# A change to a kernel

A Trainium2 kernel in raw Bass. Each change is traced through the code before it is run; then its result is given, and at the end why.

## The inputs

From the reference program:

~~~python
D_MODEL = 1024
BATCH = 1
SEQ = 1024
DEPTH = 2
DEC_BATCH = 8
DEC_SEQ = 4
PAST_LEN = 512
PAGE_SIZE = 128
HEAD_DIM = 128
N_MIXERS = 2
DIL_GROUPS = ((128, 1), (512, 4), (2048, 16))
N_GROUPS = len(DIL_GROUPS)
HEADS_PER_GROUP = 4
N_HEADS_A = N_GROUPS * HEADS_PER_GROUP
WIDTH_A_QKV = N_HEADS_A * HEAD_DIM
WIDTH_A_OUT = HEADS_PER_GROUP * HEAD_DIM
N_MEM = 256
MEM_HEADS = 4
WIDTH_MEM = MEM_HEADS * HEAD_DIM
N_HEADS_B = 8
WIDTH_B = N_HEADS_B * HEAD_DIM
CONV_W = 4
CHUNK = 64
BRANCH_A = WIDTH_A_OUT + WIDTH_MEM
BRANCH_B = WIDTH_B + WIDTH_MEM
IN_A = 3 * WIDTH_A_QKV + WIDTH_MEM + BRANCH_A
IN_B = 3 * WIDTH_B + 2 * N_HEADS_B + WIDTH_MEM + BRANCH_B
N_LAYERS_A = (DEPTH + 1) // 2
N_LAYERS_B = DEPTH // 2
N_BUCKETS = 32
MAX_EXACT = N_BUCKETS // 2
MAX_DIST = 2048
EPS = 1e-6
NEG = -1e30
SCALE = HEAD_DIM ** -0.5
kernel_name = 'dilated_swa_gated_delta_hybrid_step'
_drawn_inputs = setup_inputs
def setup_inputs(seed: int = 0) -> dict:
    key = jax.random.key(seed)
    ks = iter(jax.random.split(key, 32))
    def nrm(shape, scale):
        return jax.random.normal(next(ks), shape, jnp.float32) * scale
    def win(g):
        return (N_LAYERS_A, DEC_BATCH, min(DIL_GROUPS[g][0], PAST_LEN), HEADS_PER_GROUP, HEAD_DIM)
    mem_shape = (DEPTH, DEC_BATCH, N_MEM, MEM_HEADS, HEAD_DIM)
    dt = jnp.exp(jax.random.uniform(next(ks), (N_LAYERS_B, N_HEADS_B), jnp.float32,
                                    math.log(1e-3), math.log(1e-1)))
    return {
        'x_prompt': nrm((BATCH, SEQ, D_MODEL), 1.0),
        'x_sample': nrm((DEC_BATCH, DEC_SEQ, D_MODEL), 1.0),
        'cache_win_k0': nrm(win(0), 1.0),
        'cache_win_v0': nrm(win(0), 1.0),
        'cache_win_k1': nrm(win(1), 1.0),
        'cache_win_v1': nrm(win(1), 1.0),
        'cache_win_k2': nrm(win(2), 1.0),
        'cache_win_v2': nrm(win(2), 1.0),
        'state_conv': nrm((N_LAYERS_B, DEC_BATCH, CONV_W - 1, 3 * WIDTH_B), 1.0),
        'state_delta': nrm((N_LAYERS_B, DEC_BATCH, N_HEADS_B, HEAD_DIM, HEAD_DIM), 0.1),
        'cache_mem_k': nrm(mem_shape, 1.0),
        'cache_mem_v': nrm(mem_shape, 1.0),
        'mem_prompt': nrm((BATCH, N_MEM, D_MODEL), 1.0),
        'norm_w': 1.0 + nrm((DEPTH, D_MODEL), 0.02),
        'final_norm_w': 1.0 + nrm((D_MODEL,), 0.02),
        'rel_bias': nrm((N_BUCKETS, N_HEADS_A), 0.5),
        'w_in_a': nrm((N_LAYERS_A, D_MODEL, IN_A), D_MODEL ** -0.5),
        'w_out_a': nrm((N_LAYERS_A, BRANCH_A, D_MODEL), BRANCH_A ** -0.5),
        'w_in_b': nrm((N_LAYERS_B, D_MODEL, IN_B), D_MODEL ** -0.5),
        'conv_w': nrm((N_LAYERS_B, CONV_W, 3 * WIDTH_B), CONV_W ** -0.5),
        'a_log': jnp.log(jax.random.uniform(next(ks), (N_LAYERS_B, N_HEADS_B), jnp.float32, 1.0, 16.0)),
        'dt_bias': jnp.log(jnp.expm1(dt)),
        'o_norm_w': 1.0 + nrm((N_LAYERS_B, HEAD_DIM), 0.02),
        'w_out_b': nrm((N_LAYERS_B, BRANCH_B, D_MODEL), BRANCH_B ** -0.5),
        'w_mem_kv': nrm((DEPTH, D_MODEL, 2 * WIDTH_MEM), D_MODEL ** -0.5),
    }
def setup_inputs(seed=0):
    import zlib
    import numpy as np
    out = dict(_drawn_inputs(seed))
    spreads = {}
    factors = {}
    for name, (base, spread) in spreads.items():
        noise = np.random.default_rng([zlib.crc32(name.encode()), seed]).standard_normal(out[name].shape)
        drawn = base * np.exp(spread * noise) if base else spread * noise
        out[name] = jnp.asarray(drawn.astype(out[name].dtype))
    for name, factor in factors.items():
        out[name] = (out[name] * factor).astype(out[name].dtype)
    return out
~~~

## The kernel

This version passes the check below. Parts that the changes do not touch are left out, as marked.

~~~python
import itertools
import math
from contextlib import ExitStack
import numpy as np
import concourse.bass as bass
from concourse import mybir
from concourse.alu_op_type import AluOpType as ALU
F32 = mybir.dt.float32
ACT = mybir.ActivationFunctionType
AX = mybir.AxisListType.X
P = 128
D = 1024
KD = D // P
SEQ = 1024
NT = SEQ // P
NB, DT = 8, 4
# ... lines 17 to 23 left out
HB = 8
WB = HB * E
NMEM = 256
CW = 4
# ... lines 28 to 32 left out
PART = TOK // 3
# ... lines 34 to 36 left out
FIRST_LEVEL = 3
BASE = 1 << FIRST_LEVEL
# ... lines 39 to 51 left out
def shape_constants():
# ... lines 53 to 70 left out
    unit = j // DT == i // DT
    mats = [np.eye(P), j <= i, np.ones((P, P)),
# ... lines 73 to 84 left out
    mats = np.stack([np.asarray(m, np.float32) for m in mats], 1)
# ... lines 86 to 88 left out
(M_ID, M_CUM, M_ONE, M_GE, M_GT, M_LEV, M_BLOCK) = (0, 1, 2, 3, 4, 5, 7)
(M_SCUM, M_SONE, M_SGE, M_SGT, M_SBLK, M_HSEL) = range(M_BLOCK + 1, M_BLOCK + 7)
NMATS = M_HSEL + 1
# ... lines 92 to 94 left out
class Chain:
    def __init__(self, nc, eng, name):
        self.eng, self.sem, self.n = eng, nc.alloc_semaphore(name), 0
# ... lines 98 to 114 left out
def build(nc, ins, outs):
# ... lines 116 to 128 left out
    sb = nc.alloc_sbuf_tensor("arena", [P, size], F32)
# ... lines 130 to 140 left out
    mats = take(NMATS, P)
    mat = lambda m: mats[:, m, :]
# ... lines 143 to 184 left out
    qs, ks, vs = take(3, P), take(3, P), take(3, P)
# ... lines 186 to 200 left out
    def sem(name):
        phase_sems.append(nc.alloc_semaphore(name))
# ... lines 203 to 297 left out
    def tables_copied(pool):
        pool.wait_ge(tab_out, 32)
        pool.dma_start(toep, toep_rows.unsqueeze(1).to_broadcast([3 * H, P, 3 * P])).then_inc(tab_copied, 16)
    def sample_tables_in(pool):
        nc.gpsimd.memset(b2[:, :, :], NEG).then_inc(b2_set, 1)
        for h in range(H):
            pool.dma_start(bias_s[h * NS:(h + 1) * NS].rearrange("p g c -> p (g c)"),
                           sampb[h].unsqueeze(0).to_broadcast([NB, DT, 6 * P])).then_inc(tab_in, 16)
# ... lines 306 to 317 left out
    def _(sp):
        def x_load(n):
            sp.dma_start(xs[0:rows_in(n), n], load_in(n)).then_inc(x_in[n], 16)
        sp.dma_start(mats[:, 0:1, :], c_mats[:, 0:P].rearrange("p (m c) -> p m c", c=P)).then_inc(id_in, 16)
# ... lines 322 to 326 left out
        sp.dma_start(wb, norm_w[0].unsqueeze(0).to_broadcast([P, D])).then_inc(w_in, 16)
# ... lines 328 to 343 left out
        sp.dma_start(mats[:, 1:, :], c_mats[:, P:].rearrange("p (m c) -> p m c", c=P)).then_inc(mats_in, 16)
# ... lines 345 to 551 left out
    upper = brT[:, 8:12, :].rearrange("p a b -> p (a b)")
# ... lines 553 to 570 left out
    m1_ev, m1_tr, m1_tev = (sem(f"mem1_{n}") for n in ("read", "turned", "turned_read"))
# ... lines 572 to 580 left out
    unit = lambda s, u: 8 * s + u
    NPROD = 7
# ... lines 583 to 587 left out
    def segments():
        out, at_ = {}, FIRST_TASKS * PER_TASK
        for s in range(NSTAGE):
# ... lines 591 to 596 left out
            first, over = at_, 8 if more else 7
# ... lines 598 to 608 left out
    def ended(seg, late=None):
        lo, hi = SEG[seg]
        return [divmod(x // KH, NPROD) for x in range(lo, hi)
                if x % KH == KH - 1 and (late is None or (x >= lo + 4) == late)]
# ... lines 613 to 690 left out
    def _(pe):
        def product(t, i, k):
# ... lines 693 to 695 left out
            left, right = ring.slots[:, x, :, :], ring.slots[:, x + 1, :, :]
# ... lines 697 to 776 left out
        def turn_probs(s, u):
# ... lines 778 to 783 left out
            cs = (0, 1) if wide(g, u) else (1,)
            turn(e, [(c, pr[:, x % 2, c * P:(c + 1) * P]) for c in cs])
        def values(s, u):
            g, x, h = s % 4, unit(s, u), s // 4
            e = EBASE[g] + 56 * h + ENT[g] - (8 if g < 3 else 12) + u
            cs = (0, 1) if wide(g, u) else (1,)
            pe.wait_ge(t_read, e + 1)
            after(pe, o_read, x)
            for c in cs:
                w = pT[:, x % 2, c * P:(c + 1) * P]
                if g == 3:
                    m = nc.tensor.matmul(oB[:, 0:P], mv[:, c, h * E:(h + 1) * E], w,
                                         start=c == cs[0], stop=c == 1)
                else:
                    m = nc.tensor.matmul(oB[:, 0:P], w, vtok[:, kprev(g, u) if c == 0 else u, :],
                                         start=c == cs[0], stop=c == 1)
            m.then_inc(pv_done, 1)
# ... lines 801 to 872 left out
    def _(act):
# ... lines 874 to 909 left out
        def exps(s, u):
            g, x = s % 4, unit(s, u)
            c = 0 if wide(g, u) else P
            act.wait_ge(mx_done, x + 1)
            if g == 3:
                nm, l = stat[:, u:u + 1], stat[:, 8 + u:9 + u]
                after(act, p_norm, 8 * (s // 4) + u - 7)
            else:
                o = ow if g else og[0]
                nm, l = o[:, u, E:E + 1], o[:, u, E + 1:E + 2]
            nc.scalar.activation(pr[:, x % 2, c:256], sS[:, x % 2, c:256], ACT.Exp, bias=nm,
                                 accum_out=l).then_inc(p_done, 1)
        for t, i in ALL_FIRST:
            evacuate(t, i)
        for s in range(NSTAGE):
# ... lines 925 to 927 left out
            for u in range(8):
                for e in ended((s, "u", u), False):
                    evacuate(*e)
                if unit(s, u) >= 2:
                    act.wait_ge(pv_done, unit(s, u) - 1)
# ... lines 933 to 951 left out
    def _(dve):
# ... lines 953 to 986 left out
        def turned(e, dst, w=256, lo=0):
            dve.wait_ge(t_done, e + 1)
            nc.vector.tensor_copy(dst, tB[e % 2][:, lo:lo + w]).then_inc(t_read, 1)
# ... lines 990 to 1108 left out
    def _(pool):
        own = Chain(nc, pool, "pool_a")
        def weight_sums(pair, ns):
            x = (B0 + 2 * pair) % RING
            left, right = ring.slots[:, x, :, :], ring.slots[:, x + 1, :, :]
            before = NPROD * (2 * pair - 1)
# ... lines 1115 to 1217 left out
    (zz, qz, ktd, nsd, nev, std, ssr, smx, sexp, sn, ptv, vd, oc, ob) = (
        sem(f"wa_{n}") for n in ("zeroed", "queries_spread", "turned", "new_scores", "new_read", "scores", "scores_read",
# ... lines 1220 to 1241 left out
    def _(sp):
# ... lines 1243 to 1264 left out
        sp.dma_start(ad[:, 0, :], a_log.to_broadcast([P, HB])).then_inc(gate_in, 16)
        sp.dma_start(ad[:, 1, :], dt_bias.to_broadcast([P, HB])).then_inc(gate_in, 16)
# ... lines 1267 to 1271 left out
    def _(pool):
# ... lines 1273 to 1283 left out
        pool.dma_start(wb, norm_w[1].unsqueeze(0).to_broadcast([P, D])).then_inc(w_in, 16)
# ... lines 1285 to 1301 left out
    def _(pe):
# ... lines 1303 to 1332 left out
        def values(a, i):
            b = bank[BS if a else BV]
            j = NTL[0] + NTL[1] + nth[(a, i)]
            cache_in(j)
            if not i:
                pe.wait_ge(ptv, (6, 8)[a])
                pe.wait_ge(ssr, a + 1)
                if not a:
                    for g in range(3):
                        nc.tensor.matmul(b[:, 0:P], pn[g], vn[g], start=g == 0, stop=False)
            for h in range(H):
                x = nc.tensor.matmul(b[h * NS:(h + 1) * NS, 0:P], own_rows(a, i, h), tile_cols(j, h),
                                     start=a == 1 and i == 0, stop=i == NTL[a] - 1)
            x.then_inc(vd, 1)
# ... lines 1347 to 1369 left out
        def sums_turned(a):
            pe.wait_ge(oc, a + 1)
            nc.tensor.transpose(turn_bank(("sum", a, 0))[:, 0:P], osum, ident).then_inc(ktd, 1)
# ... lines 1373 to 1501 left out
    def _(dve):
# ... lines 1503 to 1569 left out
        def sums(a):
            w = turns[("sum", a, 0)]
            dve.wait_ge(vd, nth[(a, NTL[a] - 1)] + 1)
            if a:
                dve.wait_ge(ktd, turns[("sum", 0, 0)] + 1)
# ... lines 1575 to 1631 left out
    xpad = take(3, SEQ + CW - 1)
    xpad_s = take(3, NB * (CW - 1 + DT))
    qkvT = take(2, 3, SEQ)
    AT_at = at[0]
    AT, MT = (take(NT, P) for _ in range(2))
    LT = take(4, P)
    small_at = at[0]
    take(4, P)
# ... lines 1640 to 1651 stand in the diff
    conv_t = take(NS).rearrange("p (b t) -> p b t", t=DT)
    o_sb = take(NT, P)
    t1, r_sb, vn = take(2, P), take(2, P), take(2, P)
    S = take(2, P)
    S_of = lambda h, c: S3[(NT * h + c) % 3]
    cst = take(24, NB * (CW - 1))
    cwT = take(CW, 24)
    NG = 66
    beta, lbeta, g_, gc, gl, eg, egl, ekd = (take(NG) for _ in range(8))
    eglu = take(64)
    hd = take(2, 8, NT)
# ... lines 1663 to 1669 left out
    kdec = mkT[:, 0:H, :].rearrange("p a b -> p (a b)").rearrange("p (c e) -> p c e", e=P)
    vb = mv[:, 0:2, :].rearrange("p a b -> p (a b)").rearrange("p (c e) -> p c e", e=P)
# ... lines 1672 to 1681 left out
        "parts", "parts_read", "mm", "read", "act", "sums", "conv_turned", "conv_in"))
    GR = ((0, 4), (4, 8))
    NPB = 9
    NWB = 5
    NG_ = 2 * HB
# ... lines 1687 to 1712 stand in the diff
                work.append((G - 2, "ot"))
            if G and s in RSLOT:
                work += [(G - 1, n) for n in r_names(G - 1, s)]
    work.append((NG_ - 1, "ot"))
    place, count, read_at = {}, {"act": 0, "dve": 0}, []
    for n, (g, name) in enumerate(work):
# ... lines 1719 to 1723 left out
     cvs, spread, base, tap) = (
# ... lines 1725 to 1731 left out
    def left(eng, g, name):
        n = place[(g, name)]
        eng.wait_ge(wk, n + 1)
        return bank[3 + n % NWB]
    def readout(eng, g, name):
        who, v = read_at[place[(g, name)]]
        eng.wait_ge(reads[who], v)
    col = lambda c, h: slice(c * HB + h, c * HB + h + 1)
    hcols = lambda v, h: v[:, h:64:HB]
    RQ, RK, LK, NC_, KD_, BI, RW, SO = range(8)
    def sides(v, k, b):
        return v.rearrange("p c (r two w) -> p c r two w", two=2, w=1 << k)[:, :, :, b, :]
    def quarter(i):
        return slice(32 * i, 32 * i + 32)
# ... lines 1746 to 1749 left out
    def side(v, k, b):
        return v.rearrange("p (r two w) -> p r two w", two=2, w=1 << k)[:, :, b, :]
    PER_HEAD = NPB * KD
    IN_B = 12
    units = [(h, j, k) for h in range(HB) for j in range(NPB) for k in range(KD)]
    units += [(HB, j, k) for j in range(IN_B) for k in range(KD)]
    AHEAD = 24
    NORM_AT = 64
# ... lines 1758 to 1760 left out
    starts = [PER_HEAD + AHEAD]
    for w in slots:
        starts.append(starts[-1] + sum(a + b for a, b in w))
    assert starts[-1] == len(units)
    def units_at(G, s, half=None):
        lo = starts[G] + sum(a + b for a, b in slots[G][:s])
        mid, hi = lo + slots[G][s][0], lo + sum(slots[G][s])
# ... lines 1768 to 1776 stand in the diff
    def _(sp):
        def state_away(h):
            readout(sp, 2 * h + 1, f"su{NT - 1}")
            sp.dma_start(p_delta[0, 0, h], S_of(h, NT)).then_inc(s_out, 16)
# ... lines 1781 to 1794 left out
    def _(pe):
        def unit(h, j, k):
            i, part_ = PIECES[j] if h < HB else (j // 3, j % 3)
            b = 3 * h + i
            if k == 0:
                if part_ == 0:
                    ring.wait(pe, B1 + b)
                if h or j >= 2 * NEARLY:
                    pe.wait_ge(pr_, NPB * h + j - 2)
            m = nc.tensor.matmul(bank[j % 3][:, 0:PART], ring.slots[:, (B1 + b) % RING, k, :], part_in(k, part_),
                                 start=k == 0, stop=k == KD - 1)
            if k == KD - 1:
                m.then_inc(pd if part_ < 2 else ring.used, 1)
# ... lines 1808 to 1830 left out
        def gate_sums():
# ... lines 1832 to 1836 left out
            nc.tensor.matmul(bank[6][:, 66:130], mat(M_ONE), unit_g, start=True, stop=True).then_inc(gm2, 1)
# ... lines 1838 to 1851 left out
        def to_tiles(g, name, mms):
            o = bank_free(g, name)
            for c, (rows, l, r) in enumerate(mms):
                for i, p0 in enumerate(range(*rows, 32)):
                    m = nc.tensor.matmul(o[p0:p0 + 32, c * P // 2:(c + 1) * P // 2], l[:, 32 * i:32 * i + 32], r,
                                         start=True, stop=True)
            m.then_inc(wk, 1)
        def to_blocks(g, name, mms):
            o = bank_free(g, name)
            for i, lo, l, r in mms:
                m = nc.tensor.matmul(o[quarter(i), lo:lo + r.free_size()], l, r, start=True, stop=True)
            m.then_inc(wk, 1)
# ... lines 1864 to 1875 left out
        def chunk_step(g, s):
# ... lines 1877 to 1879 left out
            c = GR[g % 2][0] + cl
            if x == "a" and c:
                readout(pe, g if cl else g - 1, f"su{c - 1}")
                to(g, f"ks{c}", [(ch(k_), S_of(g // 2, c))])
# ... lines 1884 to 1912 stand in the diff
                if x == "x":
                    if k == FIRST_LEVEL:
                        pe.wait_ge(mt0, G + 1)
# ... lines 1916 to 1927 stand in the diff
                    if k < LEVELS - 2:
                        to_blocks(G, f"zz{k}", [(i, 16 * n, X[k][q, n, :], side(MTd[q, n, :], k, 1))
                                                for n, i, q, _ in over] +
                                  [(i, P // 2 + 16 * n, MTd[q, n, :], side(X[k][q, n, :], k, 0))
                                   for n, i, q, _ in over])
                    elif k < LEVELS - 1:
                        to_blocks(G, f"zz{k}", [(i, 32 * n, MTd[q, n, :], X[k][q, n, :]) if i % 2 else
                                                (i, 32 * n, X[k][o, n, :], MTd[o, n, :]) for n, i, q, o in over])
# ... lines 1936 to 1940 left out
        for u in units[NEARLY * KD:(NEARLY + 1) * KD]:
            unit(*u)
        gate_fold()
        for u in units[(NEARLY + 1) * KD:(NEARLY + 3) * KD]:
            unit(*u)
        gate_sums()
        for u in units[(NEARLY + 3) * KD:NORM_AT]:
# ... lines 1948 to 1954 stand in the diff
                if G < NG_:
                    matrix_step(G, s)
                if s == AT_SS and G + 1 < NG_:
                    norms(G + 1)
                if s == AT_OT and G > 1:
                    outputs(G - 2)
                for u in units_at(G, s, 0):
                    unit(*u)
# ... lines 1963 to 1968 left out
    def _(act):
        def gate_piece(j):
# ... lines 1971 to 1975 left out
            if i == 2 and part_ == 0:
                act.wait_ge(cvd, 3 * NG_)
# ... lines 1978 to 1986 left out
        def piece(h, j):
            if h == HB:
                return gate_piece(j)
            i, part_ = PIECES[j]
            if part_ == 0 and h:
                act.wait_ge(cvd, 3 * (2 * h - 1) + i + 1)
                act.wait_ge(tails, 3 * (h - 1) + i + 1)
            if part_ < 2:
                early = not h and j < NEARLY
                if not early:
                    act.wait_ge(pd, 6 * h + j + 1 - NEARLY)
                nc.scalar.copy(xpad[:, i, 3 + part_ * PART:3 + (part_ + 1) * PART],
                               bank[EARLY + j if early else j % 3][:, 0:PART]).then_inc(pr_, 1)
            else:
                act.wait_ge(ring.used, B1 + 3 * h + i + 1)
                nc.scalar.copy(xpad[:, i, 3 + 2 * PART:3 + SEQ], bank[j % 3][:, 0:TAIL])
                nc.scalar.copy(xpad_s[:, i, :].rearrange("p (b w) -> p b w", w=7)[:, :, 3:7],
                               bank[j % 3][:, TAIL:PART].rearrange("p (b t) -> p b t", t=DT)).then_inc(pr_, 1)
        def silu(g, i):
            h, gr = g // 2, g % 2
            if gr:
                act.wait_ge(cvs, 3 * h + i + 1)
                nc.scalar.activation(sd[:, i, h * NS:(h + 1) * NS], sd[:, i, h * NS:(h + 1) * NS], ACT.Silu)
            act.wait_ge(cvd, 3 * g + i + 1)
            x = qkvT[:, h % 2, i, gr * 512:(gr + 1) * 512]
            nc.scalar.activation(x, x, ACT.Silu).then_inc(sild, 1)
# ... lines 2013 to 2021 left out
        def norm_logs(g):
            w = hd[:, g // 2 % 2, :, slice(*GR[g % 2])]
            act.wait_ge(hdv, 3 * g + 1)
# ... lines 2025 to 2029 left out
        def exps(G, name, buf, lo):
            readout(act, G, name)
            for n, c in enumerate(range(*GR[G % 2])):
                i = nc.scalar.activation(buf[:, lo + n, :], buf[:, lo + n, :], ACT.Exp,
                                         bias=hd[:, G // 2 % 2, BI, c:c + 1])
            i.then_inc(exd, 1)
        def chunk_step(g, s):
# ... lines 2037 to 2045 left out
            elif x == "c":
                if not cl:
                    act.wait_ge(hdv, 3 * g + 3)
# ... lines 2049 to 2070 left out
        silu(0, 0)
        silu(0, 1)
        for j in range(4, NPB):
            piece(0, j)
        act.wait_ge(ge, 3)
# ... lines 2076 to 2092 stand in the diff
                    if G + 1 < NG_:
                        norm_roots(G + 1)
                if G and s in RSLOT:
                    chunk_step(G - 1, s)
                if G == NG_ and s == 15:
                    out_roots(NG_ - 1)
                for u in ended(units_at(G, s)):
# ... lines 2100 to 2105 stand in the diff
                    first_tap(G + 2, TAP_AT[s])
    @block.vector
    def _(dve):
        own = Chain(nc, dve, "b_dve")
        stepped = [0]
        def conv(g, i, w):
            h, gr = g // 2, g % 2
            if w == 1 and g > 1:
                dve.wait_ge(tap, 3 * (g - 2) + i + 1)
            elif w:
                after(dve, cstep, stepped[0])
            else:
                dve.wait_ge(pr_, NPB * h + (2 * i + 2 if gr == 0 else 7 + i))
            cw = cwT[:, w, i * HB + h:i * HB + h + 1]
            src = xpad[:, i, gr * 512 + w:gr * 512 + w + 512]
            dst = qkvT[:, h % 2, i, gr * 512:(gr + 1) * 512]
            if w == 0:
                x = nc.vector.tensor_scalar(dst, src, cw, None, ALU.mult)
            else:
                x = nc.vector.scalar_tensor_tensor(out=dst, in0=src, scalar=cw, in1=dst, op0=ALU.mult, op1=ALU.add)
            if w == CW - 1:
                x.then_inc(cvd, 1)
            else:
                stepped[0] += 1
                x.then_inc(cstep, 1)
        wide4 = lambda v: v.unsqueeze(1).to_broadcast([P, 4, P])
        bk = lambda b: b[:, :].rearrange("p (c i) -> p c i", i=P)
        group = lambda g: (g // 2, slice(*GR[g % 2]))
        def norm_inverses(g):
            h, cs = group(g)
            w = hd[:, h % 2, RQ:RQ + 2, cs]
            readout(dve, g, "ss")
            nc.vector.reciprocal(w, w).then_inc(hdv, 1)
        def factors(g):
            h, cs = group(g)
# ... lines 2141 to 2143 left out
            dve.wait_ge(hdv, 3 * g + 1)
            nc.vector.tensor_tensor(w[:, BI:RW + 1, :], w[:, LK:LK + 1, :].to_broadcast([P, 2, 4]), both_of(to_logs),
                                    ALU.add).then_inc(hdv, 1)
            nc.vector.tensor_tensor(w[:, NC_:KD_ + 1, :], w[:, RK:RK + 1, :].to_broadcast([P, 2, 4]),
                                    both_of(to_roots), ALU.mult)
            nc.vector.tensor_scalar(w[:, RQ, :], w[:, RQ, :], SCALE, None, ALU.mult).then_inc(hdv, 1)
        def head_terms():
# ... lines 2151 to 2153 left out
            own(nc.vector.scalar_tensor_tensor(out=to_roots[:, 0, :], in0=beta[:, 0:64], scalar=-1.0, in1=eg[:, 0:64],
                                               op0=ALU.mult, op1=ALU.mult))
        def out_factors(g):
            h, cs = group(g)
            w = hd[:, h % 2, :, cs]
            dve.wait_ge(sqrt_o, g + 1)
            own(nc.vector.reciprocal(w[:, SO, :], w[:, SO, :]))
            nc.vector.tensor_tensor(w[:, SO, :], w[:, SO, :], w[:, RQ, :], ALU.mult).then_inc(fac, 1)
        def outputs(g):
# ... lines 2163 to 2195 stand in the diff
                b = left(dve, G, level_name(k, x))
                if x == "x" and k < LEVELS - 2:
                    if not G:
                        dve.wait_ge(xzero, k - FIRST_LEVEL + 2)
                    m = side(mats[:, M_BLOCK, 32 * (k - 1):32 * k], k, 0)
                    nc.vector.tensor_tensor(sides(X[k], k, 0),
                                            b[:, 0:64].rearrange("p (c r w) -> p c r w", c=4, w=1 << k),
                                            m.unsqueeze(1).to_broadcast([P, 4] + list(m.shape[1:])),
                                            ALU.mult).then_inc(rd_dve, 1)
                elif x == "x" and k < LEVELS - 1:
                    nc.vector.tensor_copy(flat(X[k]), b[:, 0:P]).then_inc(rd_dve, 1)
                elif x == "x":
                    nc.vector.tensor_copy(X_last[hi:P, :, :],
                                          b[hi:P, 0:256].rearrange("p (c w) -> p c w", c=4)).then_inc(rd_dve, 1)
                elif k < LEVELS - 2:
                    nc.vector.tensor_tensor(both(k), both(k),
                                            b[:, 0:P].rearrange("p (t r w) -> p t r w", t=2, w=1 << k),
                                            ALU.subtract).then_inc(rd_dve, 1)
                elif k < LEVELS - 1:
                    dve.wait_ge(spread, G + 1)
                    for i, v in ((1, M_half[quarter(1), :, quarter(0)]), (2, MT[quarter(2), cs, quarter(3)]),
                                 (0, MT[quarter(0), cs, quarter(1)])):
                        z = nc.vector.tensor_scalar(v, b[quarter(i), 0:P].rearrange("p (c e) -> p c e", c=4),
                                                    -1.0, None, ALU.mult)
                    z.then_inc(rd_dve, 1)
                else:
                    nc.vector.tensor_scalar(MT[0:hi, cs, hi:P], b[0:hi, 0:256].rearrange("p (c w) -> p c w", c=4),
                                            -1.0, None, ALU.mult).then_inc(rd_dve, 1)
        NBS = 5 + 2 * (BASE - 1)
        def base_rows(G):
            dve.wait_ge(base, NBS * G + 4)
# ... lines 2227 to 2237 stand in the diff
            nc.vector.tensor_tensor(t, rows_, m[:, :, :, j:j + 1].to_broadcast([P, 4, NBASE, j]), ALU.mult).then_inc(base, 1)
            dve.wait_ge(base, done + 1)
            nc.vector.tensor_tensor(m[:, :, :, 0:j], m[:, :, :, 0:j], t, ALU.subtract).then_inc(base, 1)
        def base_turned(G):
            dve.wait_ge(base, NBS * (G + 1))
            nc.vector.transpose(flat(MTd), flat(Md)).then_inc(mt0, 1)
        def chunk_step(g, s):
            h, w = g // 2, hd[:, g // 2 % 2]
            cl, x = RSLOT[s]
            c = GR[g % 2][0] + cl
            if x == "a" and c:
                b = left(dve, g, f"ks{c}")
                nc.vector.scalar_tensor_tensor(out=r_sb[:, c % 2, :], in0=b[:, 0:P], scalar=w[:, NC_, c:c + 1],
                                               in1=vb[:, c, :], op0=ALU.mult, op1=ALU.add).then_inc(rd_dve, 1)
            elif x == "c":
                b = left(dve, g, f"av{c}")
                if c:
                    readout(dve, g, f"qs{c}")
                    nc.vector.tensor_tensor(o_sb[:, c, :], b[:, 0:P], t1[:, c % 2, :], ALU.add).then_inc(rd_dve, 1)
                else:
                    nc.vector.tensor_copy(o_sb[:, c, :], b[:, 0:P]).then_inc(rd_dve, 1)
                b = left(dve, g, f"su{c}")
                if c:
                    if c == 2 and h:
                        dve.wait_ge(s_out, 16 * h)
                    nc.vector.scalar_tensor_tensor(out=S_of(h, c + 1), in0=S_of(h, c),
                                                   scalar=egl[:, col(c, h)], in1=b[:, 0:P], op0=ALU.mult,
                                                   op1=ALU.add).then_inc(rd_dve, 1)
                else:
                    nc.vector.tensor_copy(S_of(h, 1), b[:, 0:P]).then_inc(rd_dve, 1)
# ... lines 2268 to 2280 left out
        def gates():
# ... lines 2282 to 2303 left out
            for t in range(2):
                i = nc.vector.tensor_scalar(unit_g[:, 32 * t:32 * t + 32], mats[:, M_HSEL, 32:64],
                                            g_[:, 64 + t:65 + t], None, ALU.mult)
            i.then_inc(gev, 1)
        def gate_sums_read():
            dve.wait_ge(gm2, 1)
            own(nc.vector.tensor_copy(gc, bank[5][:, 0:66]))
            own(nc.vector.tensor_copy(gl, bank[6][:, 0:66]))
            own(nc.vector.tensor_copy(eglu, bank[6][:, 66:130]))
            nc.vector.tensor_tensor(ekd, gl, gc, ALU.subtract).then_inc(gev, 1)
# ... lines 2314 to 2330 stand in the diff
                    matrix_step(G, s)
                if s == AT_OT and G > 1:
                    outputs(G - 2)
                if G and s in RSLOT:
                    chunk_step(G - 1, s)
                if s == AT_INV:
                    if G > 1:
                        out_factors(G - 2)
                    if G + 1 < NG_:
# ... lines 2340 to 2353 stand in the diff
        outputs(NG_ - 1)
    @block.gpsimd
    def _(pool):
        own = Chain(nc, pool, "b_pool")
# ... lines 2358 to 2379 left out
        def squares(g, i):
            cs = slice(GR[g % 2][0] * P, GR[g % 2][1] * P)
# ... lines 2382 to 2386 left out
        def scale_outputs(g):
            cs = slice(*GR[g % 2])
# ... lines 2389 to 2399 left out
        nc.gpsimd.memset(xpad[:, :, 0:CW - 1], 0.0).then_inc(xzero, 1)
# ... lines 2401 to 2412 left out
        for G in range(NG_ + 1):
# ... lines 2414 to 2467 left out
    def _(pe):
        def piece(j):
            b, part_ = j // 3, j % 3
            if part_ == 0:
                ring.wait(pe, B2 + b)
            pe.wait_ge(pr_ if j < IN_B + 3 else pr2d, j - 2 + NPB * HB if j < IN_B + 3 else j - 2 - IN_B)
            for k in range(KD):
                m = nc.tensor.matmul(bank[part_][:, 0:PART], ring.slots[:, (B2 + b) % RING, k, :],
                                     part_in(k, part_), start=k == 0, stop=k == KD - 1)
            m.then_inc(p2 if part_ < 2 else ring.used, 1)
# ... lines 2478 to 2483 left out
        def values(x):
            s = x // 8
            pe.wait_ge(tr2, x + 1)
            after(pe, or2, x)
            for c in range(2):
                m = nc.tensor.matmul(bank[7][:, 0:P], mv[:, 2 + c, s * E:(s + 1) * E], pT2[:, x % 2, c * P:(c + 1) * P],
                                     start=c == 0, stop=c == 1)
            m.then_inc(pv2, 1)
# ... lines 2492 to 2524 left out
    def _(act):
        def piece(j):
# ... lines 2527 to 2533 left out
            cs = slice(part_ * PART, part_ * PART + n)
# ... lines 2535 to 2567 left out
    def _(dve):
# ... lines 2569 to 2579 left out
        def turned(s, u):
            x = 8 * s + u
            dve.wait_ge(tn2, x + 1)
            nc.vector.tensor_copy(pT2[:, x % 2, :], bank[5 + x % 2][:, 0:256]).then_inc(tr2, 1)
# ... lines 2584 to 2649 left out
    LTs, ATs, Ms, Xs, rs, vns, os_, t1s, KSr = (take(2, P) for _ in range(9))
# ... lines 2651 to 2682 left out
    (zz, zd, qz, qd, ktd, std, ssr, smx, sexp, sn, ptv, vd, oc, ob) = (
        sem(f"wb_{n}") for n in ("zeroed", "deltas_zeroed", "queries_spread", "deltas_spread", "turned", "scores", "scores_read", "max",
# ... lines 2685 to 2760 left out
    def _(pool):
# ... lines 2762 to 2772 left out
        pool.dma_start(wb, final_w.unsqueeze(0).to_broadcast([P, D])).then_inc(w_in, 16)
# ... lines 2774 to 2791 left out
    def _(pe):
# ... lines 2793 to 2899 left out
        def unit(u):
# ... lines 2901 to 2943 left out
        def sample_step(t):
# ... lines 2945 to 2959 left out
            elif kind == "sum":
                pe.wait_ge(oc, 1)
                nc.tensor.transpose(turn_bank(("sum", 0))[:, 0:P], osum, ident).then_inc(ktd, 1)
# ... lines 2963 to 3247 left out
~~~

## The check

Each version is built for the chip and then run in the instruction-level simulator with its race detector on. The run must end, and the outputs must be finite and agree with the reference within bounds. A version can fail by a data race, a semaphore race, a deadlock, NaN or inf, wrong values, a read of memory that it has not written, or a refusal by the build. The simulator fills memory that was never written with NaN and refuses most reads of bytes that still belong to an earlier tile.

## Change 1, to the kernel above

~~~diff
--- before.py
+++ after.py
@@ -1640,12 +1640,13 @@
     MTd, Md = (sb[:, small_at + o:small_at + o + P].rearrange("p (c e) -> p c e", e=32) for o in (0, P + 16))
     X = {k: upper[:, P * (k - 1):P * k].rearrange("p (c e) -> p c e", e=32) for k in range(FIRST_LEVEL, LEVELS - 1)}
     NBASE = 32 // BASE
-    picked = upper[:, 0:P].rearrange("p (c j b) -> p c j b", j=BASE, b=NBASE)
+    picked = upper[:, 0:4 * (BASE - 1) * NBASE].rearrange("p (c j b) -> p c j b", c=4, b=NBASE)
     below = upper[:, P:2 * P].rearrange("p (a x) -> p a x", x=BASE)
     qsq, ksq = (upper[:, 640 + 512 * i:1152 + 512 * i].rearrange("p (c e) -> p c e", e=P) for i in range(2))
     M_half = upper[:, 1664:1920].rearrange("p (c e) -> p c e", e=P // 2)
     X_last = upper[:, 1920:2176].rearrange("p (c e) -> p c e", e=P // 2)
-    spread_rows = upper[:, 2176:2176 + 4 * BASE * 32]
+    spread_rows = upper[:, 2176:2176 + 4 * (BASE - 1) * 32]
+    LTs = [LT, upper[:, 3072:3584].rearrange("p (c e) -> p c e", e=P)]
     to_logs, to_roots = (v.rearrange("p (t n) -> p t n", t=2)
                          for v in (upper[:, 3584:3584 + 128], sb[:, small_at + 384:small_at + 512]))
     junk_s, junk_p = take(P), take(1)
@@ -1687,26 +1688,33 @@
     RSLOT = {0: (0, "a"), 1: (0, "b"), 2: (0, "c"), 4: (1, "a"), 5: (1, "b"), 6: (1, "c"),
              8: (2, "a"), 9: (2, "b"), 10: (2, "c"), 12: (3, "a"), 13: (3, "b"), 14: (3, "c")}
     SLOTS = range(16)
-    PREP = {0: ("rl", "ra"), 1: ("kk", "qk"), 10: ("kt",), 11: ("vt",)}
-    LEVEL_SLOTS = {(3, "x"): 6, (3, "z"): 7, (4, "x"): 8, (4, "z"): 9, (5, "x"): 12, (5, "z"): 13, (6, "x"): 14, (6, "z"): 15}
-    BASE_STEPS = {2: 2, 3: 2, 4: 2, 5: 1}
-    BASE_END = max(BASE_STEPS)
-    AT_SS, AT_ROOTS, AT_INV, AT_LOGS, AT_FACTORS, AT_OT = 3, 4, 5, 6, 7, 9
+    PREP = {6: ("kt",), 9: ("ra", "rl"), 11: ("qk", "kk"), 15: ("vt",)}
+    NEXT = ("rl", "kk")
+    LEVEL_SLOTS = {(3, "x"): 4, (3, "z"): 5, (4, "x"): 6, (4, "z"): 7, (5, "x"): 10, (5, "z"): 12, (6, "x"): 13, (6, "z"): 14}
+    AT_ROWS = 13
+    STEPS_BEFORE = {14: 1, 15: 1}
+    STEPS = {0: 1, 1: 2, 2: 1, 3: 1}
+    EARLY_STEPS = sum(STEPS_BEFORE.values())
+    AT_EXPS = 9
+    AT_SS, AT_ROOTS, AT_INV, AT_LOGS, AT_FACTORS, AT_OT = 3, 4, 5, 6, 7, 8
     level_in = {s: level for level, s in LEVEL_SLOTS.items()}
     def level_name(k, x):
         return f"x{k}" if x == "x" else f"zz{k}" if k < LEVELS - 1 else f"zt{k}"
-    def p_names(s):
-        return PREP.get(s, ()) + ((level_name(*level_in[s]),) if s in level_in else ())
+    def p_names(G, s):
+        names = [(G + (n in NEXT), n) for n in PREP.get(s, ())]
+        if s in level_in:
+            names.append((G, level_name(*level_in[s])))
+        return [(g, n) for g, n in names if g < NG_]
     def r_names(g, s):
         cl, x = RSLOT[s]
         c = GR[g % 2][0] + cl
         return {"a": (f"ks{c}", f"qs{c}") if c else (), "b": (f"tr{c}",), "c": (f"av{c}", f"su{c}")}[x]
     reader_of = lambda n: "act" if n == "ss" or n[:2] in ("qs", "tr") else "dve"
-    work = [(0, "ss")]
+    work = [(0, "ss"), (0, "rl"), (0, "kk")]
     for G in range(NG_ + 1):
         for s in SLOTS:
             if G < NG_:
-                work += [(G, n) for n in p_names(s)]
+                work += p_names(G, s)
             if s == AT_SS and G + 1 < NG_:
                 work.append((G + 1, "ss"))
             if s == AT_OT and G > 1:
@@ -1768,9 +1776,9 @@
         return units[lo if half != 1 else mid:mid if half == 0 else hi]
     def ended(us):
         return [(h, j) for h, j, k in us if k == KD - 1]
-    TAP_AT = {3: 0, 8: 1, 11: 2}
-    conv_at = {4: (0, 1), 5: (0, 2), 7: (0, 3), 9: (1, 1), 11: (1, 2), 12: (1, 3), 13: (2, 1), 14: (2, 2), 15: (2, 3)}
-    silu_at = {7: 0, 12: 1, 15: 2}
+    TAP_AT = {0: 0, 4: 1, 11: 2}
+    conv_at = {1: (0, 1), 3: (0, 2), 4: (0, 3), 5: (1, 1), 7: (1, 2), 8: (1, 3), 12: (2, 1), 14: (2, 2), 15: (2, 3)}
+    silu_at = {12: 0, 13: 1}
     layer_b = ExitStack()
     block = layer_b.enter_context(nc.Block())
     @block.sync
@@ -1884,29 +1892,35 @@
                 to(g, f"qs{c}", [(ch(q), S_of(g // 2, c))])
             elif x == "b":
                 readout(pe, g, f"zt{LEVELS - 1}")
-                if c:
-                    readout(pe, g, f"ks{c}")
+                readout(pe, g, f"ks{c}" if c else "vt")
                 to(g, f"tr{c}", [(MT[:, c, :], r_sb[:, c % 2, :] if c else vb[:, c, :])])
             elif x == "c":
                 readout(pe, g, f"tr{c}")
                 to(g, f"av{c}", [(AT[:, c, :], vn[:, c % 2, :])])
                 to(g, f"su{c}", [(kdec[:, c, :], vn[:, c % 2, :])])
-        def matrix_step(G, s):
+        def turned(G, name):
             h, cs = G // 2, range(*GR[G % 2])
             q, k_, v = (qkvT[:, h % 2, i, :] for i in range(3))
             ch = lambda t, c: t[:, c * P:(c + 1) * P]
-            if s == 0:
+            if name == "rl":
                 pe.wait_ge(hdv, 3 * G + 2)
                 to(G, "rl", [(hd[:, h % 2, RW, c:c + 1].to_broadcast([P, P]), None) for c in cs])
+            elif name == "ra":
                 to(G, "ra", [(gc[:, col(c, h)].to_broadcast([P, P]), None) for c in cs])
-            elif s == 1:
+            elif name == "kk":
                 pe.wait_ge(sild, 3 * (G + 1))
                 to(G, "kk", [(ch(k_, c), ch(k_, c)) for c in cs])
+            elif name == "qk":
                 to(G, "qk", [(ch(k_, c), ch(q, c)) for c in cs])
-            if "kt" in PREP.get(s, ()):
+            elif name == "kt":
                 to(G, "kt", [(ch(k_, c), None) for c in cs])
-            if "vt" in PREP.get(s, ()):
+            elif name == "vt":
                 to(G, "vt", [(ch(v, c), None) for c in cs])
+        def matrix_step(G, s):
+            cs, lt = range(*GR[G % 2]), LTs[G % 2]
+            for g, name in p_names(G, s):
+                if name in PREP.get(s, ()):
+                    turned(g, name)
             if s in level_in:
                 k, x = level_in[s]
                 over = [(n, i, quarter(i), quarter(i ^ 1)) for n in range(4) for i in range(4)]
@@ -1916,12 +1930,12 @@
                     else:
                         readout(pe, G, f"zz{k - 1}")
                     if k < LEVELS - 2:
-                        to_blocks(G, f"x{k}", [(i, 16 * n, LT[q, n, q], side(Md[q, n, :], k, 0))
+                        to_blocks(G, f"x{k}", [(i, 16 * n, lt[q, n, q], side(Md[q, n, :], k, 0))
                                                for n, i, q, _ in over])
                     elif k < LEVELS - 1:
-                        to_blocks(G, f"x{k}", [(i, 32 * n, LT[o, n, q], Md[o, n, :]) for n, i, q, o in over])
+                        to_blocks(G, f"x{k}", [(i, 32 * n, lt[o, n, q], Md[o, n, :]) for n, i, q, o in over])
                     else:
-                        to_tiles(G, f"x{k}", [((P // 2, P), LT[0:P // 2, n, P // 2:P], M_half[0:P // 2, n, :])
+                        to_tiles(G, f"x{k}", [((P // 2, P), lt[0:P // 2, n, P // 2:P], M_half[0:P // 2, n, :])
                                               for n in range(4)])
                 else:
                     readout(pe, G, f"x{k}")
@@ -1948,7 +1962,13 @@
             unit(*u)
         pe.wait_ge(gev, 3)
         norms(0)
-        for u in units[NORM_AT:PER_HEAD + AHEAD]:
+        for u in units[NORM_AT:PER_HEAD + KD]:
+            unit(*u)
+        turned(0, "rl")
+        for u in units[PER_HEAD + KD:PER_HEAD + 2 * KD]:
+            unit(*u)
+        turned(0, "kk")
+        for u in units[PER_HEAD + 2 * KD:PER_HEAD + AHEAD]:
             unit(*u)
         for G in range(NG_ + 1):
             for s in SLOTS:
@@ -2076,17 +2096,21 @@
         norm_roots(0)
         norm_logs(0)
         silu(0, 2)
-        for i in range(3):
-            silu(1, i)
-        for u in ended(units[PER_HEAD:PER_HEAD + AHEAD]):
-            piece(*u)
+        first, second, third = ended(units[PER_HEAD:PER_HEAD + AHEAD])
+        piece(*first)
+        silu(1, 0)
+        exps(0, "rl", LT, 0)
+        piece(*second)
+        silu(1, 1)
+        silu(1, 2)
+        piece(*third)
         for G in range(NG_ + 1):
             for s in SLOTS:
                 if G < NG_:
-                    if s == 0:
-                        exps(G, "rl", LT, 0)
-                    elif s == 1:
+                    if s == AT_EXPS:
                         exps(G, "ra", AT, GR[G % 2][0])
+                        if G + 1 < NG_:
+                            exps(G + 1, "rl", LTs[(G + 1) % 2], 0)
                 if s == AT_ROOTS:
                     if G > 1:
                         out_roots(G - 2)
@@ -2100,6 +2124,8 @@
                     piece(*u)
                 if s == AT_LOGS and G + 1 < NG_:
                     norm_logs(G + 1)
+                if 0 < G < NG_ - 1 and s == 0:
+                    silu(G + 1, 2)
                 if G + 2 < NG_ and s in silu_at:
                     silu(G + 2, silu_at[s])
                 if G + 2 < NG_ and s in TAP_AT:
@@ -2163,33 +2189,40 @@
             b = left(dve, g, "ot")
             nc.vector.tensor_scalar(brT[:, g // 2, g % 2 * 512:(g % 2 + 1) * 512], b[:, :], onw, None,
                                     ALU.mult).then_inc(rd_dve, 1)
+        def turned(G, name):
+            h, cs = group(G)
+            lt, factors_of = LTs[G % 2], hd[:, h % 2]
+            b = left(dve, G, name)
+            if name == "rl":
+                nc.vector.tensor_tensor(lt, bk(b), wide4(mat(M_GT)), ALU.add).then_inc(rd_dve, 1)
+            elif name == "ra":
+                nc.vector.tensor_tensor(AT[:, cs, :], bk(b), wide4(mat(M_GE)), ALU.add).then_inc(rd_dve, 1)
+            elif name == "kk":
+                dve.wait_ge(exd, 2 * G + 1)
+                nc.vector.tensor_tensor(lt, lt, bk(b), ALU.mult).then_inc(rd_dve, 1)
+            elif name == "qk":
+                dve.wait_ge(exd, 2 * G + 2)
+                nc.vector.tensor_tensor(AT[:, cs, :], AT[:, cs, :], bk(b), ALU.mult).then_inc(rd_dve, 1)
+            elif name == "kt":
+                dve.wait_ge(hdv, 3 * G + 3)
+                nc.vector.tensor_tensor(kdec[:, cs, :], bk(b), factors_of[:, KD_, cs].unsqueeze(2)
+                                        .to_broadcast([P, 4, P]), ALU.mult).then_inc(rd_dve, 1)
+            elif name == "vt":
+                nc.vector.tensor_tensor(vb[:, cs, :], bk(b), hcols(beta, h)[:, cs].unsqueeze(2)
+                                        .to_broadcast([P, 4, P]), ALU.mult).then_inc(rd_dve, 1)
+        def choose_blocks(G):
+            readout(dve, G, "kk")
+            for i in range(4):
+                q = quarter(i)
+                nc.vector.tensor_tensor(picked[q].rearrange("p c j b -> p c b j"),
+                                        LTs[G % 2][q, :, q].rearrange("p c (b j) -> p c b j", j=BASE)[:, :, :, 1:],
+                                        mats[q, M_HSEL, 4:4 + NBASE].unsqueeze(1).unsqueeze(3)
+                                        .to_broadcast([32, 4, NBASE, BASE - 1]), ALU.mult).then_inc(base, 1)
         def matrix_step(G, s):
             h, cs = group(G)
-            w = hd[:, h % 2]
-            if s == 0:
-                for name, buf, m in (("rl", LT[:, :, :], M_GT), ("ra", AT[:, cs, :], M_GE)):
-                    b = left(dve, G, name)
-                    nc.vector.tensor_tensor(buf, bk(b), wide4(mat(m)), ALU.add).then_inc(rd_dve, 1)
-            elif s == 1:
-                for t, (name, buf) in enumerate((("kk", LT[:, :, :]), ("qk", AT[:, cs, :]))):
-                    dve.wait_ge(exd, 2 * G + t + 1)
-                    b = left(dve, G, name)
-                    nc.vector.tensor_tensor(buf, buf, bk(b), ALU.mult).then_inc(rd_dve, 1)
-                    if t == 0:
-                        readout(dve, G, "kk")
-                        for i in range(4):
-                            q = quarter(i)
-                            nc.vector.tensor_tensor(picked[q].rearrange("p c j b -> p c b j"),
-                                                    LT[q, :, q].rearrange("p c (b j) -> p c b j", j=BASE),
-                                                    mats[q, M_HSEL, 4:4 + NBASE].unsqueeze(1).unsqueeze(3)
-                                                    .to_broadcast([32, 4, NBASE, BASE]), ALU.mult).then_inc(base, 1)
-            for name, buf, f in (("kt", kdec, w[:, KD_, cs]), ("vt", vb, hcols(beta, h)[:, cs])):
+            for g, name in p_names(G, s):
                 if name in PREP.get(s, ()):
-                    b = left(dve, G, name)
-                    if name == "kt":
-                        dve.wait_ge(hdv, 3 * G + 3)
-                    nc.vector.tensor_tensor(buf[:, cs, :], bk(b), f.unsqueeze(2).to_broadcast([P, 4, P]),
-                                            ALU.mult).then_inc(rd_dve, 1)
+                    turned(g, name)
             if s in level_in:
                 k, x = level_in[s]
                 hi = P // 2
@@ -2227,11 +2260,11 @@
             nc.vector.tensor_copy(Md, mats[:, M_HSEL, 64:96].unsqueeze(1).to_broadcast([P, 4, 32]))
             nc.vector.transpose(spread_rows.rearrange("p (a b e) -> p a b e", b=NBASE, e=BASE),
                                 picked.rearrange("p c j b -> p (c j) b").unsqueeze(3)
-                                .to_broadcast([P, 4 * BASE, NBASE, BASE])).then_inc(base, 1)
+                                .to_broadcast([P, 4 * (BASE - 1), NBASE, BASE])).then_inc(base, 1)
         def base_step(G, n):
             j = BASE - 1 - n
             done = NBS * G + 5 + 2 * n
-            rows_ = spread_rows.rearrange("p (c j b e) -> p c j b e", c=4, j=BASE, b=NBASE)[:, :, j, :, 0:j]
+            rows_ = spread_rows.rearrange("p (c j b e) -> p c j b e", c=4, b=NBASE, e=BASE)[:, :, j - 1, :, 0:j]
             m = Md.rearrange("p c (b e) -> p c b e", e=BASE)
             t = below.rearrange("p (c b) x -> p c b x", c=4)[:, :, :, 0:j]
             dve.wait_ge(base, done)
@@ -2314,17 +2347,27 @@
         gate_rows_read()
         gates()
         dve.wait_ge(xzero, 1)
-        for g in range(2):
-            for i in range(3):
-                for w in range(CW):
-                    conv(g, i, w)
-                if (g, i) == (0, 0):
-                    gate_sums_read()
-                if (g, i) == (0, 2):
-                    norm_inverses(0)
+        for i in range(3):
+            for w in range(CW):
+                conv(0, i, w)
+            if not i:
+                gate_sums_read()
+        norm_inverses(0)
+        for w in range(CW):
+            conv(1, 0, w)
         dve.wait_ge(ge, 3)
         head_terms()
         factors(0)
+        turned(0, "rl")
+        for w in range(CW):
+            conv(1, 1, w)
+        turned(0, "kk")
+        choose_blocks(0)
+        for w in range(CW):
+            conv(1, 2, w)
+        base_rows(0)
+        for n in range(EARLY_STEPS):
+            base_step(0, n)
         for G in range(NG_ + 1):
             for s in SLOTS:
                 if G < NG_:
@@ -2340,14 +2383,21 @@
                         norm_inverses(G + 1)
                 if s == AT_FACTORS and G + 1 < NG_:
                     factors(G + 1)
-                if G < NG_ and s in BASE_STEPS:
-                    before = sum(n for t, n in BASE_STEPS.items() if t < s)
-                    if not before:
-                        base_rows(G)
-                    for n in range(before, before + BASE_STEPS[s]):
+                if G < NG_ and s in STEPS:
+                    first = EARLY_STEPS + sum(n for t, n in STEPS.items() if t < s)
+                    for n in range(first, first + STEPS[s]):
                         base_step(G, n)
-                    if s == BASE_END:
+                    if first + STEPS[s] == BASE - 1:
                         base_turned(G)
+                if G + 1 < NG_:
+                    if s == AT_ROWS - 2:
+                        choose_blocks(G + 1)
+                    elif s == AT_ROWS:
+                        base_rows(G + 1)
+                    elif s in STEPS_BEFORE:
+                        first = sum(n for t, n in STEPS_BEFORE.items() if t < s)
+                        for n in range(first, first + STEPS_BEFORE[s]):
+                            base_step(G + 1, n)
                 if G + 2 < NG_ and s in conv_at:
                     conv(G + 2, *conv_at[s])
         out_factors(NG_ - 1)
~~~

### Trace

1. The hunks, in order.
   - Layout: `picked` shrinks to 112 columns and `spread_rows` to 896. `LTs` adds a second LT at `upper[:, 3072:3584]`.
   - Schedule: `PREP`, `NEXT`, `LEVEL_SLOTS`, the base-step tables, `AT_EXPS` and `AT_OT` change. `p_names` now returns pairs, and `work` starts with ss, rl, kk of group 0.
   - `TAP_AT`, `conv_at` and `silu_at` move.
   - PE: step "b" waits on vt when c is 0. A new `turned` appears, and the level matmuls use `lt`. The prologue issues rl and kk.
   - ACT: silu, piece and exps are reordered in the prologue. Exps move to slot 9, and the third silu moves to slot 0 of the next iteration.
   - DVE: `turned` and `choose_blocks` are split out, seven picked columns replace eight, and the prologue and base steps are pipelined.

2. Layout. X[3..5] occupies 256:640, qsq and ksq 640:1664, M_half 1664:1920, X_last 1920:2176. `spread_rows` is 4*7*32 = 896, so it ends at 3072. LTs[1] runs 3072:3584 and to_logs starts at 3584. `picked` is 0:112 and `below` 128:256. No printed view overlaps. Whether a left-out view uses 3200:3584 cannot be seen. A later `LTs, ATs, ... = (take(2, P)...` rebinds the name in the sample phase. `zz` and `block` are rebound between phases too, so layer B would need to be emitted before that line; its closing line is left out.

3. Picked columns. The source `[:, :, :, 1:]` is [32,4,4,7], as are the permuted output and the mask. All three operands start on quarter q. The transpose takes a = 28 blocks of 4*8 = 32 columns, 896 in all. `base_step` has j = 7 down to 1 and reads index `j - 1` with e 0:j. Old column 0 was never read. This closes.

4. Work order against issue order. PE emits ss(0), rl(0), kk(0): n = 0, 1, 2 in banks 3, 4, 5. Bank 5 held gate sums. PE passes `wait_ge(gev, 3)` before norms, which `gate_sums_read`, reading banks 5 and 6, satisfies. Inside the loop, n = 3 is ss(1), n = 4 is x3 (slot 4), followed by zz3. Slot 9 gives ra(G), rl(G+1), then tr; slot 11 gives qk(G), kk(G+1). PE and DVE both walk `p_names` in this order, then the level, ot and chunk work. At G = 15 the filter `g < NG_` drops rl and kk of 16. The counts agree.

5. exd. The prologue gives rl(0) = 1. Slot 9 of G = 0 gives ra(0) = 2 and rl(1) = 3. DVE qk(0) waits 2 and kk(1) waits 3. At G = 14, ra(14) = 30 and rl(15) = 31; at G = 15, ra(15) = 32. All match 2G+1 and 2G+2.

6. base. NBS = 19: four picks, one row spread, fourteen step increments. Early steps: 1 + 1. Then slots 0 to 3 do 1, 2, 1, 1, seven in all. The sum reaches 7 only at slot 3, so `base_turned` runs once, before x3 at slot 4. Picks of G+1 at slot 11 begin from 19(G+1). In a middle trip, G = 7, the picks raise base from 152 to 156, and `base_rows(8)` waits 156.

7. Is Md overwritten at slot 13 while still read? The last PE reader is x5 at slot 10, which DVE waits for through `left`. The diagonal copies are covered by `dve.wait_ge(spread, G + 1)` at zz5, slot 12. zz5 reads MTd, and DVE has its result before slot 12 ends; MTd is next rewritten at slot 3 of the following iteration. M_half, which x6 reads at slot 13, is a separate area. This closes.

8. Is the LT half reused too early? rl(G+1) at slot 9 writes the half of group G-1. Its last reader is x6(G-1) at slot 13 of the earlier iteration, consumed by DVE then. The first level read of the new half waits `mt0`, which DVE raises after kk. This closes.

9. Chunk operands. vt now comes at slot 15, after zt6 at 14. For c = 0, `tr` reads vb directly, and the new `readout(pe, g, ... "vt")` covers it. For c = 4, ks4's DVE read itself reads vb after DVE's vt. AT's qk and kdec's kt come before zt6 in rd_dve order, and PE waits for zt6. This closes.

10. Prologue cycle? DVE finishes conv(1,0), so cvd = 4. ACT `piece(*first)` needs cvd 4 and tails 1; silu(1,0) needs cvd 4. PE rl needs hdv 2 from `factors(0)`, which precedes DVE's rl. Then exps(0) raises exd to 1. conv(1,1) makes cvd 5, which silu(1,1) and the third piece need. PE kk needs sild 3 from head 0's first group, already issued. conv(1,2) makes cvd 6 for silu(1,2), before the third piece. PE's three units need pr_ 7, 8, 9, all from head 0. The printed engines have no cycle. The first piece now waits for `tails` before silu(1,0). If the hidden producer of `tails` waited on that silu, it would hang; the line is left out.

11. Silu order. silu(G+2,0) runs at slot 12 and silu(G+2,1) at 13. The third runs at slot 0 of the following iteration as `silu(G + 1, 2)` for G = 1 to 14, groups 2 to 15. The sild order stays 3g+i+1. kk(G+1) at slot 11 needs 3(G+2), whose last silu is at slot 0 of that iteration. conv i = 2 ends at slot 15 before it. This closes.

12. Taps move to slots 0 and 4. The overwritten q slice belongs to group G-2, whose last qs was at slot 12 of iteration G-1; ACT reads that result itself. k's ks precedes qs on PE, and the Trainium skill says matmuls complete in program order. New data: an even G needs pieces 0 and 1 at slot 0, inside the 24 units AHEAD if that lead recurs each head, and piece 3 by slot 4. An odd G needs piece 6 at slot 0, i.e. 56 units; 24 plus half of 72 is 60. The per-slot unit table is left out, but an even spread of about 2.25 gives 11 by slot 4, above the 8 and 4 required.

13. Can Pool, which is unchanged, hang the later silus? Squares of group G+2 wait for sild, and spread(G) must come before DVE's zz5 at slot 12. ACT's silu i = 1 at slot 13 follows a tr that needs DVE's ks read after zz5. A hang would need Pool to place those squares ahead of spread(G). Pool's loop is left out, so this remains a possibility only.

14. hd and operands. rl(G+1) reads RW after `hdv` 3(G+1)+2, which factors raise at slot 7; the logs at slot 6 precede it. kt(G) follows the sild wait made at kk(G). The PE, ACT and DVE operands stay in SBUF or in a single PSUM bank.

15. Weighing. Every printed count, buffer reuse and bank order closes. The riskiest new access is Md being rebuilt at slot 13 for the next group, closed by `dve.wait_ge(spread, G + 1)` together with zz5's `left`. The remaining doubts are hidden Pool order, which could hang, and a hidden view in `upper`. No fault is shown, so a pass is forecast.

Verdict before the run: it passes the check (chance of passing: 70 in 100).

### Result

The version failed with a data race.

~~~text
RaceCondition: Single-core race (core 0)
READ(arena) without proper synchronization with prior op WRITE(arena) which is DVE instruction #2167, but this READ is only synchronized with DVE instructions through #2166.
Prior Instruction I-18971 : DVE TensorTensor wait:S[b_work_done]>=538 out=[dt.float32@arena_set+29568:[[53200, 128], [1, 512]]] in=[dt.float32@bank5_set:[[512, 128], [1, 512]], dt.float32@arena_set+48987:[[53200, 128], [8, 4], [0, 128]]] op=AluOpType.mult  update:S[b_work_read_dve]++1
Current Instruction I-18973 : DVE TensorScalarPtr wait:S[b_work_done]>=539 out=[dt.float32@arena_set+47508:[[53200, 128], [1, 128]]] in=[dt.float32@bank6_set:[[512, 128], [1, 128]], dt.float32@arena_set+49632:[[53200, 128], [1, 1]], dt.float32@arena_set+29568:[[53200, 128], [1, 128]]] op0=AluOpType.mult reverse0=False op1=AluOpType.add reverse1=False apply_transpose=False is_tensor_scalar_addr=False is_scalar_tensor_tensor=True is_tensor_tensor_scan=False negate_second_output=False  update:S[b_work_read_dve]++1
~~~

## Trying a fix

The message names two adjacent DVE instructions. The prior one waits `b_work_done` >= 538 and writes 512 columns at arena+29568: `vt`, writing `vb[:, 4:8]`. The current one waits for 539 and reads the first 128 of those columns as `in1`: `ks4`. Counting `work` through `vt` of G = 15 gives 224 preparations and levels, 16 `ss`, 14 `ot` and 284 chunk entries, which is 538. Step 9 took DVE program order as enough; a VectorE read after a VectorE write of the same bytes needs a wait or an explicit drain. In earlier trips `base_step(G + 1, n)` runs after `vt` and waits on `base`; at G = 15 `G + 1 < NG_` drops it. `15: ("vt",)` in `PREP` set this off. The repair can make DVE wait for `vt` itself. Doing so at the reader keeps the schedule, and `readout` already names that count.

~~~diff
--- before.py
+++ after.py
@@ -2280,4 +2280,5 @@
             c = GR[g % 2][0] + cl
             if x == "a" and c:
+                readout(dve, g, "vt")
                 b = left(dve, g, f"ks{c}")
                 nc.vector.scalar_tensor_tensor(out=r_sb[:, c % 2, :], in0=b[:, 0:P], scalar=w[:, NC_, c:c + 1],
~~~

`readout` makes DVE wait for the `b_work_read_dve` increment of `vt`, which precedes `ks4` on the same engine, so the read is ordered and no cycle arises. No count or buffer changes. Later increments follow the wait. The failure came at the end of the last group's preparation, so most of the schedule has already run; the final chunk steps and the comparison with the reference remain the risk. Chance of passing: 88 in 100.

The patched version passed the check.

The run confirms that the missing wait was the only fault the check finds; the patched version was not run on a chip. The patch cures it: the wait names the increment of `vt` itself. The lines that fill `read_at`, from which `readout` takes that count, are left out; the pass bears the count out. The repair did not have to name `vt`: a wait for a later DVE increment, such as `base_step` makes for its own multiply, would also have ordered the read. It stands in every step "a" with c above 0, although other waits cover most of them already. No part of the change is given up. Putting `vt` back before zz5 would also do, but would undo that line.

## Why change 1 failed

A Vector-engine read of SBUF must be ordered after an earlier Vector-engine write of the same bytes by a wait or an explicit drain; that program order is not enough comes from the message and from the Trainium skill's VectorE page.

Before the change, vt sat at slot 11. DVE's read of x5 followed at slot 12, zz5 waited for that read, and DVE's wait for zz5 covered vt. With vt at slot 15, the `left` of ks4 in the next slot 0 covers no DVE read later than "su3", which comes just before vt: the message's #2166.

The skill says the DRAIN does not make such a read safe, but its measured copy was stale in the writer's last columns, while these are its first. Harm on a chip is unclear.

The trace in hindsight. Step 9 went wrong: "ks4's DVE read itself reads vb after DVE's vt." It took program order on one queue for completion. The needed trace was of what DVE waits for between vt and ks4. Step 6 had the base steps in hand but did not see that they covered vt by accident and vanish at G = 15.

Step 15's "No fault is shown" falls with step 9. The hang left open in steps 10 and 13 did not occur in the patched version.

To carry over. When a Vector write, a later Vector read of the same bytes or a wait between them is moved, find an explicit drain between the two, or a semaphore wait before the read that covers the write, by its own increment or that of a later compute instruction of the same engine, and check the last group separately, where neighbouring steps that supplied one drop out.
